# A change to a kernel

A Trainium2 kernel in Tile for eight cores. Each change is traced through the code before it is run; then its result is given, and at the end why.

## The inputs

From the reference program:

~~~python
D_MODEL = 1024
BATCH = 1
SEQ = 128
DEPTH = 1
DEC_BATCH = 1
DEC_SEQ = 1024
PAST_LEN = 128
GRID_W = 64
N_HEADS = 16
HEAD_DIM = 64
D_RWKV = N_HEADS * HEAD_DIM
D_CONV = D_MODEL
CONV_W = 3
D_DECAY_LORA = 64
D_AAA_LORA = 64
D_GATE_LORA = 128
D_FF = 4 * D_MODEL
N_BRANCH = 2
D_IN_PROJ = 3 * D_RWKV + 2 * D_DECAY_LORA + 2 * D_AAA_LORA + D_GATE_LORA + 3 * D_CONV + N_BRANCH * D_MODEL
EPS = 1e-6
LNX_EPS = 64e-5
kernel_name = 'bidir_rwkv7_shortconv_flow_step'
_drawn_inputs = setup_float32
def setup_float32(seed: int = 0) -> dict:
    key = jax.random.key(0)
    ks = jax.random.split(key, 32)
    def nrm(i, shape, scale):
        return scale * jax.random.normal(ks[i], shape, dtype=jnp.float32)
    st_shape = (DEC_BATCH, DEPTH, N_HEADS, HEAD_DIM, HEAD_DIM)
    return {
        'x_prompt': nrm(0, (BATCH, SEQ, D_MODEL), 1.0),
        'x_sample': nrm(1, (DEC_BATCH, DEC_SEQ, D_MODEL), 1.0),
        'state_rwkv_fwd': nrm(2, st_shape, 0.5),
        'state_rwkv_bwd': nrm(3, st_shape, 0.5),
        'c': nrm(4, (DEC_BATCH, D_MODEL), 1.0),
        'c_ctx': nrm(5, (D_MODEL,), 1.0),
        'norm1_g': 1.0 + nrm(6, (DEPTH, D_MODEL), 0.05),
        'norm2_g': 1.0 + nrm(7, (DEPTH, D_MODEL), 0.05),
        'w_ada': nrm(8, (DEPTH, D_MODEL, 6 * D_MODEL), 0.5 * D_MODEL ** -0.5),
        'b_ada': nrm(9, (DEPTH, 6 * D_MODEL), 0.02),
        'w_in': nrm(10, (DEPTH, D_MODEL, D_IN_PROJ), D_MODEL ** -0.5),
        'w0': -1.0 + nrm(11, (DEPTH, 2, D_RWKV), 0.3),
        'w2': nrm(12, (DEPTH, 2, D_DECAY_LORA, D_RWKV), 0.1),
        'a0': nrm(13, (DEPTH, 2, D_RWKV), 0.1),
        'a2': nrm(14, (DEPTH, 2, D_AAA_LORA, D_RWKV), 0.5 * D_AAA_LORA ** -0.5),
        'g2': nrm(15, (DEPTH, D_GATE_LORA, D_RWKV), D_GATE_LORA ** -0.5),
        'k_k': 0.85 + nrm(16, (DEPTH, D_RWKV), 0.05),
        'k_a': 1.0 + nrm(17, (DEPTH, D_RWKV), 0.05),
        'r_k': nrm(18, (DEPTH, N_HEADS, HEAD_DIM), 0.1),
        'lnx_w': 1.0 + nrm(19, (DEPTH, D_RWKV), 0.05),
        'lnx_b': nrm(20, (DEPTH, D_RWKV), 0.02),
        'conv_w': nrm(21, (DEPTH, CONV_W, D_CONV), CONV_W ** -0.5),
        'w_pa': nrm(22, (DEPTH, D_RWKV, D_MODEL), D_RWKV ** -0.5),
        'w_pb': nrm(23, (DEPTH, D_CONV, D_MODEL), D_CONV ** -0.5),
        'w_o': nrm(24, (DEPTH, D_MODEL, D_MODEL), D_MODEL ** -0.5),
        'w_ff1': nrm(25, (DEPTH, D_MODEL, D_FF), D_MODEL ** -0.5),
        'w_ff2': nrm(26, (DEPTH, D_FF, D_MODEL), D_FF ** -0.5),
        'final_norm_g': 1.0 + nrm(27, (D_MODEL,), 0.05),
    }
def setup_float32(seed=0):
    import zlib
    import numpy as np
    out = dict(_drawn_inputs(seed))
    spreads = {}
    factors = {'state_rwkv_fwd': 8.0,
     'state_rwkv_bwd': 8.0,
     'k_k': 22.925,
     'lnx_w': 8.0,
     'lnx_b': 42.744,
     'norm2_g': 3.048}
    for name, (base, spread) in spreads.items():
        noise = np.random.default_rng([zlib.crc32(name.encode()), seed]).standard_normal(out[name].shape)
        drawn = base * np.exp(spread * noise) if base else spread * noise
        out[name] = __import__('jax').numpy.asarray(drawn.astype(out[name].dtype))
    for name, factor in factors.items():
        out[name] = (out[name] * factor).astype(out[name].dtype)
    return out
def setup_inputs():
    return {k: jnp.asarray(v).astype(jnp.bfloat16) for k, v in setup_float32(0).items()}
~~~

## The kernel

This version passes the check below. Parts that the changes do not touch are left out, as marked.

~~~python
import math
from contextlib import ExitStack
import ml_dtypes
import numpy as np
from concourse import bass, mybir
from concourse.kernels.custom_comms.mesh import (
    tile_mesh_allgather_device,
    tile_mesh_alltoall_device,
)
BF = mybir.dt.bfloat16
F32 = mybir.dt.float32
AF = mybir.ActivationFunctionType
ALU = mybir.AluOpType
GROUPS = [list(range(8))]
AXES = ("core_a", "core_b", "hbm")
C0 = 0.5 * math.exp(-0.5)
# ... lines 17 to 24 stand in the diff
        "b_ada": (None, AXES),
        "w0": (None, None, AXES),
        "w2": (None, None, None, AXES),
        "a0": (None, None, AXES),
        "a2": (None, None, None, AXES),
        "g2": (None, None, AXES),
        "k_k": (None, AXES),
        "k_a": (None, AXES),
        "r_k": (None, AXES, None),
        "lnx_w": (None, AXES),
        "lnx_b": (None, AXES),
        "conv_w": (None, None, AXES),
    }
def _constants():
    i = np.arange(64)
    row, col = np.meshgrid(i, i, indexing="ij")
    parts, where, at = [], {}, 0
# ... lines 42 to 48 left out
    put("ident", np.eye(128))
# ... lines 50 to 65 left out
def kernel(tc, ins, outs):
# ... lines 67 to 69 left out
    with es:
        main = es.enter_context(tc.sbuf_pool(name="main", bufs=1))
        class Region:
            def __init__(self, lo, hi):
                self.at, self.hi = lo, hi
            def tile(self, shape, dt, name):
                n = int(np.prod(shape[1:])) * (4 if dt == F32 else 2)
                n = (n + 31) // 32 * 32
                t = main.tile(shape, dt, name=name, tag=name, offset=self.at)
                self.at += n
                assert self.at <= self.hi, (name, self.at, self.hi)
                return t
        A0, B0, C0_, P0, END = 0, 65536, 65536 + 49152, 65536 + 49152 + 65536, 212800
        sb = Region(P0, END)
        se = Region(A0, B0)
        sx = Region(B0, C0_)
        pz = es.enter_context(tc.psum_pool(name="pz", bufs=2))
# ... lines 87 to 90 left out
        def wps(shape, dt=F32):
            return pw.tile(shape, dt, tag="w", name="wps")
        def cps(shape, dt=F32):
            return pc.tile(shape, dt, tag="c", name="cps")
        pid = sync.partition_id()
        cnp, cw = _constants()
        cdram = nc.inline_tensor(cnp, name="consts")
        cst = sb.tile([128, cnp.shape[1]], BF, name="cst")
        def K(name):
# ... lines 100 to 106 stand in the diff
        epsl = sb.tile([128, 1], F32, name="epsl")
# ... lines 108 to 117 stand in the diff
        start = ExitStack()
        start.enter_context(tc.manual_schedule(engines={ET_.SP, ET_.PE, ET_.DVE, ET_.Activation}))
        zero = se.tile([128, 512], BF, name="zero")
        dve.memset(zero[:], 0.0)
        for _ in range(10):
            pwarm = zps([128, 512])
            pe.matmul(pwarm[:], lhsT=zero[:, 0:128], rhs=zero[:], start=True, stop=True)
        dve.memset(eps6[:], 1e-6)
# ... lines 126 to 134 stand in the diff
        def vload(eng, half, name, ap, n):
            eng.dma_start(out=vrow[half][at[half] : at[half] + n, :], in_=ap)
            rows[name] = 32 * half + at[half]
            at[half] += n
        def by128(ap):
            return ap.rearrange("(a b) -> a b", b=128)
        w2s = sb.tile([128, 128], BF, name="w2s")
        a2s = sb.tile([128, 128], BF, name="a2s")
        g2s = sb.tile([128, 128], BF, name="g2s")
        stl = sb.tile([128, 2, 64], BF, name="stl")
# ... lines 145 to 196 stand in the diff
            pe.transpose(pv[:, 0:n], vrow[half][:, :], ident[0:n, 0:n])
            dve.tensor_copy(vec[:, 32 * half : 32 * half + n], pv[:, 0:n])
# ... lines 199 to 205 stand in the diff
        dve.tensor_tensor(
            out=sc[:].rearrange("p k c -> p c k"),
            in0=cth[:].rearrange("p (c k) -> p c k", c=2),
            in1=vec[:, 0:16].rearrange("p (c k) -> p c k", c=2),
            op=ALU.mult,
        )
        pm = zps([128, 6, 2])
        for t in range(6):
            for kt in range(8):
# ... lines 215 to 240 stand in the diff
        sh1, sc1, gt1, sh2, sc2, gt2 = [modall[:, 8 * j : 8 * j + 8, :] for j in range(6)]
        m1 = sb.tile([128, 8, 2], F32, name="m1")
        m2 = sb.tile([128, 8, 2], F32, name="m2")
        g1h = sb.tile([128, 8, 2], F32, name="g1h")
        dve.scalar_tensor_tensor(out=m1[:], in0=sc1, scalar=1.0, in1=V("g1", 0, 8).unsqueeze(2).to_broadcast([128, 8, 2]), op0=ALU.add, op1=ALU.mult)
        tok = [slice(0, 128), slice(128, 144)]
        def modulate(eng, out, in_, kt, s):
            if eng is act:
# ... lines 249 to 267 stand in the diff
        lo_at = sb.at
        loall = sb.tile([128, 8, 3, 144], BF, name="loall")
        def low_rank():
            pl = wps([128, 3, 144])
            for j in range(3):
# ... lines 273 to 280 stand in the diff
                loall[:].rearrange("p r j t -> p r (j t)"),
                lo[:].rearrange("p j t -> p (j t)"),
                "R p f -> S p R f",
                replica_groups=GROUPS,
            )
            dve.tensor_copy(wz[3][:, 0, 0:1], lo[:, 2, 0:1])
# ... lines 287 to 301 stand in the diff
        kT = r_base.tile([128, 1152], BF, name="kT")
        kkn = r_base.tile([128, 1152], BF, name="kkn")
        vT = r_base.tile([128, 1152], BF, name="vT")
        upad = r_conv.tile([128, 16, 66], BF, name="upad")
        ppad = r_conv.tile([128, 130], BF, name="ppad")
        cvo = r_conv.tile([128, 1152], BF, name="cvo")
        kk0 = r_kk.tile([128, 1152], BF, name="kk0")
        kks = r_kk.tile([128, 1152], BF, name="kks")
# ... lines 310 to 322 stand in the diff
        cgs = r_hi.tile([128, 8, 3, 144], BF, name="cgs")
        kds_at = r_hi.at
        kds = r_hi.tile([128, 1152], BF, name="kds")
        gout = r_hi.tile([128, 1152], BF, name="gout")
        ccz = sb.tile([128, 1152], BF, name="ccz")
        cgr_at = sb.at
        cgr = sb.tile([128, 8, 3, 144], BF, name="cgr")
        xa_at = sb.at
        xa = sb.tile([128, 8, 144], BF, name="xa")
        xar = sb.tile([128, 8, 144], BF, name="xar")
        Pm = Region(B0 + 18432, B0 + 18432 + 6144).tile([128, 36, 64], BF, name="Pm")
# ... lines 334 to 350 left out
        def zpieces(g, evac):
            def piece(r0, n):
                ps = zps([128, 2, 144])
                for kt in range(8):
                    pe.matmul(ps[:], lhsT=wz[g][:, kt, :], rhs=xall[:, r0 : r0 + n, kt, :], start=kt == 0, stop=kt == 7)
                evac(r0, n, ps)
            return [lambda r0=r0: piece(r0, 2) for r0 in (0, 2, 4, 6)]
        def sview(t, r0, n):
            a = r0 * 128 + (128 if r0 >= 4 else 0)
            return t[:, a : a + n * 128].rearrange("p (r t) -> p r t", r=n)
        def pview(t, r0, n):
            return t[:, 512 + r0 * 16 : 512 + (r0 + n) * 16].rearrange("p (r t) -> p r t", r=n)
        def ev_copy(dst):
            def ev(r0, n, ps):
                act.activation(sview(dst, r0, n), ps[:, 0:n, 0:128], AF.Copy)
                act.activation(pview(dst, r0, n), ps[:, 0:n, 128:144], AF.Copy)
            return ev
        tanhs = []
        def ev_copy_dve(dst):
            def ev(r0, n, ps):
                dve.tensor_copy(sview(dst, r0, n), ps[:, 0:n, 0:128])
                dve.tensor_copy(pview(dst, r0, n), ps[:, 0:n, 128:144])
            return ev
        def ev_gate(j):
            def ev(r0, n, ps):
                tanhs.append(act.activation(cgs[:, r0 : r0 + n, j, :], ps[:, 0:n, :], AF.Tanh, scale=0.5))
            return ev
        def ev_u(r0, n, ps):
            dve.tensor_tensor(out=sview(ccz, r0, n), in0=ps[:, 0:n, 0:128], in1=sview(ccz, r0, n), op=ALU.mult)
            dve.tensor_tensor(out=pview(ccz, r0, n), in0=ps[:, 0:n, 128:144], in1=pview(ccz, r0, n), op=ALU.mult)
        def ev_cb(r0, n, ps):
            dve.tensor_tensor(out=cgs[:, r0 : r0 + n, 0, 0:128], in0=ps[:, 0:n, 0:128], in1=sview(cvo, r0, n), op=ALU.mult)
            dve.tensor_tensor(out=cgs[:, r0 : r0 + n, 0, 128:144], in0=ps[:, 0:n, 128:144], in1=pview(cvo, r0, n), op=ALU.mult)
# ... lines 384 to 390 left out
        def conv_tap(j):
# ... lines 392 to 397 left out
            dve.tensor_tensor(out=cvo[:], in0=cvo[:], in1=kds[:], op=ALU.add)
        def w3(name):
            return ins[name][0].rearrange("(a p) m -> p a m", p=128)
        wpb = Region(C0_ - 16384, C0_).tile([128, 8, 1024], BF, name="wpb")
        wpa = Region(B0, B0 + 16384).tile([128, 8, 1024], BF, name="wpa")
        wo = Region(B0 + 16384, B0 + 32768).tile([128, 8, 1024], BF, name="wo")
        wf1 = [Region(A0 + 8192 * kt, B0).tile([128, 4096], BF, name=f"wf1_{kt}") for kt in range(8)]
        wf2 = [Region(C0_ + 8192 * i, P0).tile([128, 4, 1024], BF, name=f"wf2_{i}") for i in range(8)]
        def mm1152(lhsT, rhs_sample, rhs_prompt):
            for i in range(2):
                a = wps([128, 512])
                pe.matmul(a[:], lhsT=lhsT, rhs=rhs_sample(i), start=True, stop=True)
                yield a, slice(640 * i, 640 * i + 512)
            b = wps([128, 128])
# ... lines 412 to 420 left out
                loall[rows_, :, j, 128:144],
            )
        hw0 = sb.tile([128, 4], F32, name="hw0")
        dve.tensor_scalar(out=hw0[:, 0:2], in0=V("w0", 0, 2), scalar1=0.5, scalar2=None, op0=ALU.mult)
        dve.tensor_scalar(out=hw0[:, 2:4], in0=V("a0", 0, 2), scalar1=0.5, scalar2=None, op0=ALU.mult)
        kah = sb.tile([128, 2], F32, name="kah")
        dve.tensor_scalar(out=kah[:, 0:1], in0=V("k_a"), scalar1=0.5, scalar2=None, op0=ALU.mult)
        dve.tensor_scalar(out=kah[:, 1:2], in0=V("k_a"), scalar1=-0.5, scalar2=1.0, op0=ALU.mult, op1=ALU.add)
# ... lines 429 to 454 stand in the diff
            dve.tensor_tensor(out=AR[d][:, :, 0, :], in0=ch(kkn), in1=ET[:, :, o : o + 64], op=ALU.mult)
            dve.tensor_tensor(out=Bc[d][:], in0=ch(bch), in1=EN[:], op=ALU.mult)
            dve.tensor_tensor(out=AR[d][:, :, 1, :], in0=ch(rT), in1=ET[:, :, 1:65], op=ALU.mult)
            dve.tensor_tensor(out=Kc[d][:], in0=ch(kd[d]), in1=EN[:], op=ALU.mult)
        halfspan = [[(0, 10, 0), (20, 28, 10)], [(10, 20, 8), (28, 36, 0)]]
        unit = [None] * 36
        uof = {}
# ... lines 462 to 476 left out
        def st_AM(u, n, part):
            d, c0 = unit[u]
            src = (Bc, Kc)[part][d]
            p = wps([128, 4, 2, 64])
# ... lines 481 to 486 left out
            else:
                act.activation(out, p[:, 0:n, :, :], AF.Copy)
# ... lines 489 to 491 left out
        def st_T(u0, u1):
            n = u1 - u0
            d, s0 = unit[u0]
            p = wps([128, 2, 5, 64], BF)
            for i in range(n):
                for j, src in ((0, Bc[d]), (1, Kc[d])):
                    for h in range(2):
                        q = quad(h)
                        pe.transpose(p[q, j, i, :], src[q, s0 + i, :], ident[q, q])
            dve.tensor_copy(BK[:, :, u0:u1, :], p[:, :, 0:n, :])
            p2 = wps([128, 5, 64], BF)
            for i in range(n):
                for h in range(2):
                    q = quad(h)
                    pe.transpose(p2[q, i, :], AR[d][q, s0 + i, 0, :], ident[q, q])
            act.activation(At[:, u0:u1, :], p2[:, 0:n, :], AF.Copy)
        def st_Z0(a, b):
# ... lines 509 to 511 left out
            dve.tensor_tensor(out=Zm[:, a:b, :], in0=Zm[:, a:b, :], in1=K("eye2").unsqueeze(1).to_broadcast([128, n, 64]), op=ALU.add)
        def st_X0(u0, u1):
            n = u1 - u0
            p = wps([128, 5, 64], BF)
            for i in range(n):
                for h in range(2):
                    q = quad(h)
                    pe.transpose(p[q, i, :], Zm[q, u0 + i, :], ident[q, q])
            act.activation(Xm[:, u0:u1, :], p[:, 0:n, :], AF.Copy)
# ... lines 521 to 526 left out
        def st_P(u0, u1, m):
            d = unit[u0][0]
            n = u1 - u0
            p = wps([128, 5, 32])
# ... lines 531 to 541 left out
        def st_XZ(u0, u1, m):
            d = unit[u0][0]
            n = u1 - u0
            last = m == LEVELS[-1]
            pz_ = wps([128, 5, 32])
# ... lines 547 to 549 left out
            if not last:
                px = wps([128, 5, 32])
                pairmm(lambda q: px[q, 0:n, :], lambda q: ident[q, q], lambda q: half(Xm[q, u0:u1, :], m, d), True, False)
# ... lines 553 to 555 left out
                act.activation(half(Xm[:, u0:u1, :], m, d), blocks(px[:, 0:n, :], m), AF.Copy)
# ... lines 557 to 559 left out
            dve.tensor_tensor(out=zc, in0=blocks(pz_[:, 0:n, :], m), in1=zc, op=ALU.add)
        def st_AkV(u0, u1):
            n = u1 - u0
            p = wps([128, 5, 64])
# ... lines 564 to 566 left out
            act.activation(AkV[:, u0:u1, :], p[:, 0:n, :], AF.Copy)
        def st_GH(u0, u1):
            n = u1 - u0
            p = wps([128, 5, 64])
# ... lines 571 to 573 left out
            act.activation(Gt[:, u0:u1, :], p[:, 0:n, :], AF.Copy, scale=-1.0)
            p2 = wps([128, 5, 64])
# ... lines 576 to 578 left out
            act.activation(Hm[:, u0:u1, :], p2[:, 0:n, :], AF.Copy)
        def st_MN(u0, u1):
            n = u1 - u0
            p = wps([128, 5, 64])
# ... lines 583 to 585 left out
            dve.tensor_tensor(out=MT[:, u0:u1, :], in0=p[:, 0:n, :], in1=K("eye2").unsqueeze(1).to_broadcast([128, n, 64]), op=ALU.add)
            p2 = wps([128, 5, 64])
# ... lines 588 to 592 left out
        def st_RG(u0, u1):
            n = u1 - u0
            d, s0 = unit[u0]
            p = wps([128, 5, 64])
            pairmm(lambda q: p[q, 0:n, :], lambda q: ident[q, q], lambda q: AR[d][q, s0 : s0 + n, 1, :], True, False)
# ... lines 598 to 600 left out
            act.activation(RG[:, u0:u1, :], p[:, 0:n, :], AF.Copy)
        def bonus_in():
            dve.tensor_tensor(out=kds[:], in0=kd[0][:], in1=kd[1][:], op=ALU.add)
            dve.tensor_tensor(out=kds[:], in0=kds[:], in1=rT[:], op=ALU.mult)
            dve.tensor_scalar(out=kds[:], in0=kds[:], scalar1=V("r_k"), scalar2=None, op0=ALU.mult)
# ... lines 606 to 608 left out
        def do_gout():
            for p, s in mm1152(g2s[:], lambda i: loall[:, 4 * i : 4 * i + 4, 2, 0:128], loall[:, :, 2, 128:144]):
                act.activation(gout[:, s], p[:], AF.Copy)
        def vtm():
            for c0 in (0, 10):
                p = wps([128, 8, 64])
                for c in range(c0, c0 + 8):
                    pairmm(lambda q: p[q, c - c0, :], lambda q: ch(vT)[q, c, :], lambda q: K("proj")[q, q])
                act.activation(Vt[:, c0 : c0 + 8, :], p[:], AF.Copy)
            p = wps([128, 2, 64], BF)
            for c in (8, 9):
                for h in range(2):
                    q = quad(h)
                    pe.transpose(p[q, c - 8, :], ch(vT)[q, c, :], ident[q, q])
            dve.tensor_copy(Vt[:, 8:10, :], p[:])
        def chain(d, c, s_in, s_out):
# ... lines 625 to 627 left out
            dve.scalar_tensor_tensor(out=s_out, in0=p[:], scalar=PC[:, u : u + 1], in1=Nm[:, u, :], op0=ALU.mult, op1=ALU.add)
        def state_in(d, c):
            if c < 16:
                return sst[:, c if d == 0 else 15 - c, d, :]
            first = 16 + d
            return None if c == first else Nm[:, uc(d, first), :]
        def run_y(tag, chunks, views, gviews):
            n = len(chunks)
            w = n * 64
            p = wps([128, 8, 64])
# ... lines 638 to 655 left out
            if not centred:
                wkv = r_ln.tile([128, w], BF, name=f"wkv{tag}")
                act.activation(wkv[:], py, AF.Copy)
                yield
                pj = wps([128, 512])
                pe.matmul(pj[:, 0:w], lhsT=K("proj"), rhs=wkv[:], start=True, stop=True)
                py = pj[:, 0:w]
            act.activation(ysq[:], py, AF.Square)
            yield
            pv_ = wps([128, 512])
            pe.matmul(pv_[:, 0:w], lhsT=K("blk"), rhs=ysq[:], start=True, stop=True)
            with tc.issue_after(third.ins):
                act.activation(lrs[:], pv_[:, 0:w], AF.Ln, bias=epsl[:], scale=1.0 / 64)
            act.activation(lrs[:], lrs[:], AF.Exp, scale=-0.5)
# ... lines 670 to 672 left out
            eng.tensor_scalar(out=yc[:], in0=yc[:], scalar1=V("lw"), scalar2=V("lb"), op0=ALU.mult, op1=ALU.add)
            y3 = yc[:].rearrange("p (a t) -> p a t", a=len(views))
            for a, (sl, o) in enumerate(zip(views, gviews)):
                eng.tensor_tensor(out=y3[:, a, :], in0=y3[:, a, :], in1=bon[:, sl], op=ALU.add)
# ... lines 677 to 684 left out
        def new_states():
            pst = cps([128, 2, 64], BF)
            for d in range(2):
                for h in range(2):
                    q = quad(h)
                    pe.transpose(pst[q, d, :], sst[q, 19, d, :], ident[q, q])
            r_so = Region(kds_at, kds_at + 2304)
# ... lines 692 to 694 left out
            tile_mesh_allgather_device(
                tc, sog[:].rearrange("p r d k -> p r (d k)"), so[:].rearrange("p d k -> p (d k)"), "R p f -> S p R f", replica_groups=GROUPS
# ... lines 697 to 703 left out
        def pb_steps():
            for j0, n in ((0, 3), (3, 3), (6, 2)):
                ps = zps([128, 3, 144])
                for j in range(j0, j0 + n):
                    for kt in range(8):
                        pe.matmul(ps[:, j - j0, :], lhsT=wpb[:, kt, j * 128 : j * 128 + 128], rhs=cgr[:, kt, 0, :], start=kt == 0, stop=kt == 7)
                        if kt % 2:
                            yield
                dve.scalar_tensor_tensor(out=tb[:, j0 : j0 + n, :], in0=cgr[:, j0 : j0 + n, 2, :], scalar=1.0, in1=ps[:, 0:n, :], op0=ALU.add, op1=ALU.mult)
        def run(pieces):
# ... lines 714 to 724 stand in the diff
            for p, s in mmflat(K("blk"), kks):
                with tc.issue_after(second.ins):
# ... lines 727 to 735 stand in the diff
            prep_c(0)
            zc = zpieces(3, ev_copy(ccz)) + zpieces(6, ev_gate(1))
# ... lines 738 to 744 stand in the diff
            prep_c(1)
            st_Z0(0, 10)
            bonus_in()
            run(zc[0:2])
            st_T(0, 5)
            st_T(5, 10)
            run(zc[2:4])
            run(am(20, 28, 0) + am(20, 28, 1))
            run(zc[4:6])
            st_X0(0, 5)
            st_X0(5, 10)
            run(am(10, 20, 0))
            run(zc[6:])
            st_Z0(10, 20)
            run(am(10, 20, 1))
            st_T(10, 15)
            st_T(15, 20)
            def levels(groups, fill):
                for m in LEVELS:
                    for g in groups:
                        st_P(*g, m)
                    if fill:
                        run(fill.pop(0))
                    for g in groups:
                        st_XZ(*g, m)
                    if fill:
                        run(fill.pop(0))
                for f in fill:
                    run(f)
# ... lines 774 to 777 left out
            zg = zpieces(7, ev_gate(2)) + zpieces(4, ev_u)
            run(of(st_X0, *early[2:]))
# ... lines 780 to 794 left out
            with tc.issue_after(tanhs[-1].ins):
                third = act.preload_act_table_set(ln_exp)
            more = zpieces(5, ev_cb)
            p0 = cps([128, 2, 64])
            for d in range(2):
                pairmm(lambda q: p0[q, d, :], lambda q: stl[q, d, :], lambda q: K("proj")[q, q])
# ... lines 801 to 809 left out
            f1 = ins["w_ff1"][0].rearrange("(a p) m -> p a m", p=128)
# ... lines 811 to 814 left out
            def gates_out():
                tile_mesh_alltoall_device(
                    tc, cgr[:].rearrange("p r j t -> p r (j t)"), cgs[:].rearrange("p r j t -> p r (j t)"), replica_groups=GROUPS
# ... lines 818 to 839 left out
            run(of(st_GH, *later[0:2]) + of(st_MN, *later[0:2]) + steps(7) + of(st_GH, *later[2:4]) + steps(8) + of(st_MN, *later[2:4]))
# ... lines 841 to 850 left out
            def chunk_out(r0, r1):
                return xa[:, r0:r1, 0:128]
# ... lines 853 to 875 left out
            tile_mesh_alltoall_device(tc, xar[:], xa[:], replica_groups=GROUPS)
# ... lines 877 to 882 left out
        r_cg = Region(cgr_at, cgr_at + 6912)
        r_xa = Region(xa_at, xa_at + 2304)
        r_sq = Region(xa_at + 2304, xa_at + 4608)
        sh2b = sb.tile([128, 8, 2], BF, name="sh2b")
        dve.tensor_copy(sh2b[:], sh2)
        r_pa = Region(B0, B0 + 16384)
        r_o = Region(B0 + 16384, B0 + 32768)
        r_pb = Region(B0 + 32768, B0 + 49152)
        def proj(w, rhs, nk, ncol, ev):
            for j0 in range(0, ncol, 3):
# ... lines 893 to 897 left out
                ev(j0, n, ps[:, 0:n, :])
        def ev_a(j0, n, ps):
            dve.scalar_tensor_tensor(out=mT[:, j0 : j0 + n, :], in0=cgr[:, j0 : j0 + n, 1, :], scalar=1.0, in1=ps, op0=ALU.add, op1=ALU.mult)
            dve.tensor_tensor(out=mT[:, j0 : j0 + n, :], in0=mT[:, j0 : j0 + n, :], in1=tb[:, j0 : j0 + n, :], op=ALU.add)
# ... lines 902 to 904 left out
        def resid(dst, base, gate, then):
            def ev(j0, n, ps):
                for j in range(n):
                    for s in range(2):
                        dve.scalar_tensor_tensor(out=dst[:, j0 + j, tok[s]], in0=ps[:, j, tok[s]], scalar=gate[:, j0 + j, s : s + 1], in1=base[:, j0 + j, tok[s]], op0=ALU.mult, op1=ALU.add)
                act.activation(sq[:, j0 : j0 + n, :], dst[:, j0 : j0 + n, :], AF.Square)
                then(j0, n)
            return ev
        def rownorm(dst):
# ... lines 914 to 916 left out
            act.activation(dst[:], ps[:], AF.Ln, bias=eps6[:], scale=1.0 / 1024)
            act.activation(dst[:], dst[:], AF.Exp, scale=-0.5)
        y1 = r_cg.tile([128, 8, 144], BF, name="y1")
        def scaled(j0, n):
            for j in range(j0, j0 + n):
                act.activation(y1[:, j, tok[0]], x1[:, j, tok[0]], AF.Copy, scale=m2[:, j, 0:1])
                pool.tensor_scalar(out=y1[:, j, tok[1]], in0=x1[:, j, tok[1]], scalar1=m2[:, j, 1:2], scalar2=None, op0=ALU.mult)
        proj(lambda kt: wo[:, kt, :], lambda kt: mT[:, kt, :], 8, 8, resid(x1, xT, g1h, scaled))
# ... lines 925 to 927 left out
        for k0 in (0, 4):
            ks = slice(k0, k0 + 4)
            dve.tensor_tensor(out=xn2[:, ks, :], in0=y1[:, ks, :], in1=rs2[:].unsqueeze(1).to_broadcast([128, 4, 144]), op=ALU.mult)
            for s in range(2):
                v = xn2[:, ks, tok[s]]
                dve.tensor_tensor(out=v, in0=v, in1=sh2b[:, ks, s : s + 1].to_broadcast([128, 4, (128, 16)[s]]), op=ALU.add)
# ... lines 934 to 941 left out
        r_out = Region(A0, B0)
# ... lines 943 to 951 left out
        with tc.collective(replica_groups=GROUPS, shared_outs=[ysg[:], ypg[:], rsg[:]], sems=3) as cc:
            s_y, s_p, s_r = cc.sems
            sent = []
            def piece_out(j0, n):
                for j in range(j0, j0 + n):
                    act.activation(yT[:, j, :], x2[:, j, :], AF.Copy, scale=V("fng", j))
                po = wps([128, 4, 128], BF)
                for j in range(n):
                    pe.transpose(po[:, j, :], yT[:, j0 + j, 0:128], ident)
                cols = slice(128 * j0, 128 * (j0 + n))
                dve.tensor_copy(ys[:, cols], po[:, 0:n, :].rearrange("p k t -> p (k t)"))
                sent.append(cc.remote_dma_broadcast_einops(ysg[:, :, cols], ys[:, cols], remote_sem=s_y, repeat="R p f -> S p R f"))
# ... lines 964 to 969 left out
            act.activation(rsc[:], ps[:, 0:1], AF.Ln, bias=eps6[:], scale=1.0 / 1024)
            act.activation(rsc[:], rsc[:], AF.Exp, scale=-0.5)
            i_r = cc.remote_dma_broadcast_einops(rsg[:], rsc[:], remote_sem=s_r, repeat="R p f -> S p (R f)")
            act.activation(rsp[:], ps[:, 16:32], AF.Ln, bias=eps6[:], scale=1.0 / 1024)
            act.activation(rsp[:], rsp[:], AF.Exp, scale=-0.5)
            dve.tensor_tensor(out=yp[:], in0=yT[:, :, 128:144], in1=rsp[:].unsqueeze(1).to_broadcast([128, 8, 16]), op=ALU.mult)
            i_p = cc.remote_dma_broadcast_einops(
                ypg[:].rearrange("p r k t -> p r (k t)"), yp[:].rearrange("p k t -> p (k t)"), remote_sem=s_p, repeat="R p f -> S p R f"
            )
            cc.wait_inc(s_y, sum(sent), acquire=[ysg[:]])
            cc.wait_inc(s_r, i_r, acquire=[rsg[:]])
            cc.wait_inc(s_p, i_p, acquire=[ypg[:]])
        for r in range(8):
            sc_ = rsg[:, r : r + 1]
            if r % 3 == 2:
                act.activation(yo[:, r, :], ysg[:, r, :], AF.Copy, scale=sc_)
# ... lines 986 to 989 left out
        po2 = wps([128, 8, 128], BF)
        for kt in range(8):
            pe.transpose(po2[:, kt, :], ypk[:, kt, :, :].rearrange("p r t -> p (r t)"), ident)
        act.activation(yps[:], po2[:].rearrange("p k t -> p (k t)"), AF.Copy)
        sync.dma_start(out=outs[0][0], in_=yps[:])
~~~

## The check

Each version is built for the chip and then run in the instruction-level simulator with its race detector on. The run must end, and the outputs must be finite and agree with the reference within bounds. A version can fail by a data race, a semaphore race, a deadlock, NaN or inf, wrong values, a read of memory that it has not written, or a refusal by the build. The simulator fills memory that was never written with NaN and refuses most reads of bytes that still belong to an earlier tile. Tile gives a tile its slot at its first write; tiles of one tag take their slots in the order in which the code first writes them, while other ready work may be reordered; a deadlock over slots is found when the kernel is built.

## Change 1, to the kernel above

~~~diff
--- before.py
+++ after.py
@@ -17,8 +17,6 @@
 LEVELS = (2, 4, 8, 16, 32)
 def input_shard_spec():
     return {
-        "x_prompt": (None, AXES, None),
-        "x_sample": (None, AXES, None),
         "state_rwkv_fwd": (None, None, AXES, None, None),
         "state_rwkv_bwd": (None, None, AXES, None, None),
         "w_ada": (None, None, AXES),
@@ -100,7 +98,6 @@
             a, n = cw[name]
             return cst[:, a : a + n]
         xs = se.tile([128, 1024], BF, name="xs")
-        xp = se.tile([16, 1024], BF, name="xp")
         vrow = [sb.tile([n, 128], BF, name=f"vrow{i}") for i, n in enumerate((22, 36))]
         vec = sb.tile([128, 72], F32, name="vec")
         eps6 = sb.tile([128, 1], F32, name="eps6")
@@ -108,10 +105,11 @@
         xT = sb.tile([128, 8, 144], BF, name="xT")
         modall = sb.tile([128, 48, 2], F32, name="modall")
         fng = sb.tile([128, 8], F32, name="fng")
+        xpb = se.tile([128, 1024], BF, name="xpb")
+        xp = se.tile([16, 1024], BF, name="xp")
         wada = se.tile([128, 8, 768], BF, name="wada")
         wlo = se.tile([128, 8, 384], BF, name="wlo")
         xall = sx.tile([128, 8, 8, 144], BF, name="xall")
-        xhT = se.tile([128, 8, 144], BF, name="xhT")
         xno = se.tile([128, 8, 144], BF, name="xno")
         wz = [(sx if g < 7 else sb).tile([128, 8, 128], BF, name=f"wz{g}") for g in range(8)]
         ET_ = mybir.EngineType
@@ -126,9 +124,7 @@
         dve.memset(epsl[:], 64e-5)
         ln_exp = "natural_log_exp_and_others"
         first = act.preload_act_table_set(ln_exp)
-        sync.dma_start(out=xs[:], in_=ins["x_sample"][0])
-        act.dma_start(out=xp[:], in_=ins["x_prompt"][0])
-        sync.dma_start(out=cst[:], in_=cdram[:, :])
+        sync.dma_start(out=cst[:, 0:128], in_=cdram[:, 0:128])
         w_in3 = ins["w_in"][0].rearrange("(a p) m -> p a m", p=128)
         rows = {}
         at = [0, 0]
@@ -145,52 +141,35 @@
         vload(sync, 0, "c", by128(ins["c"][0]), 8)
         vload(pool, 0, "cx", by128(ins["c_ctx"][:]), 8)
         vload(act, 0, "b_ada", by128(ins["b_ada"][0]), 6)
-        sync.dma_start(out=wada[:], in_=ins["w_ada"][0].rearrange("(a p) m -> p a m", p=128))
-        vload(sync, 1, "g1", by128(ins["norm1_g"][0]), 8)
-        vload(sync, 1, "g2n", by128(ins["norm2_g"][0]), 8)
-        vload(sync, 1, "fng", by128(ins["final_norm_g"][:]), 8)
-        vload(sync, 1, "w0", ins["w0"][0], 2)
-        vload(sync, 1, "a0", ins["a0"][0], 2)
-        vload(sync, 1, "k_k", ins["k_k"][:, :], 1)
-        vload(sync, 1, "k_a", ins["k_a"][:, :], 1)
-        vload(sync, 1, "r_k", ins["r_k"][:].rearrange("o h k -> o (h k)"), 1)
+        wa = ins["w_ada"][0].rearrange("(a p) m -> p a m", p=128)
+        for h in range(2):
+            sync.dma_start(out=wada[:, :, 384 * h : 384 * h + 384], in_=wa[:, :, 384 * h : 384 * h + 384])
+        sync.dma_start(out=xs[:], in_=ins["x_sample"][0, bass.ds(pid * 128, 128), :])
+        sync.dma_start(out=xpb[:], in_=ins["x_prompt"][0])
+        sync.dma_start(out=xp[:], in_=ins["x_prompt"][0, bass.ds(pid * 16, 16), :])
+        vload(act, 1, "g1", by128(ins["norm1_g"][0]), 8)
+        vload(act, 1, "g2n", by128(ins["norm2_g"][0]), 8)
+        vload(act, 1, "fng", by128(ins["final_norm_g"][:]), 8)
+        vload(act, 1, "w0", ins["w0"][0], 2)
+        vload(act, 1, "a0", ins["a0"][0], 2)
+        vload(pool, 1, "k_k", ins["k_k"][:, :], 1)
+        vload(pool, 1, "k_a", ins["k_a"][:, :], 1)
+        vload(pool, 1, "r_k", ins["r_k"][:].rearrange("o h k -> o (h k)"), 1)
         vload(sync, 1, "lw", ins["lnx_w"][:, :], 1)
         vload(sync, 1, "lb", ins["lnx_b"][:, :], 1)
         vload(sync, 1, "cw", ins["conv_w"][0], 3)
-        sync.dma_start(out=w2s[:], in_=ins["w2"][0].rearrange("d l m -> (d l) m"))
-        sync.dma_start(out=a2s[:], in_=ins["a2"][0].rearrange("d l m -> (d l) m"))
-        sync.dma_start(out=g2s[:], in_=ins["g2"][0])
-        sync.dma_start(out=stl[:, 0, :], in_=ins["state_rwkv_fwd"][0, 0].rearrange("h v k -> (h v) k"))
-        sync.dma_start(out=stl[:, 1, :], in_=ins["state_rwkv_bwd"][0, 0].rearrange("h v k -> (h v) k"))
+        sync.dma_start(out=wlo[:], in_=w_in3[:, :, 3072:3456])
         def V(name, i=0, n=1):
             return vec[:, rows[name] + i : rows[name] + i + n]
         ident = K("ident")
-        ss = sb.tile([128, 2], F32, name="ss")
+        ss = sb.tile([128, 3], F32, name="ss")
         junk = se.tile([128, 1024], BF, name="junk")
-        junk2 = se.tile([16, 1024], BF, name="junk2")
-        dve.memset(ss[:], 1.0)
-        act.activation(junk[:], xs[:], AF.Square, accum_out=ss[:, 0:1])
-        dve.scalar_tensor_tensor(out=junk2[:], in0=xp[:], scalar=1.0, in1=xp[:], op0=ALU.mult, op1=ALU.mult, accum_out=ss[0:16, 1:2])
-        rs = sb.tile([128, 2], F32, name="rs")
-        with tc.issue_after(first.ins):
-            act.activation(rs[:], ss[:], AF.Ln, bias=eps6[:], scale=1.0 / 1024)
-        act.activation(rs[:], rs[:], AF.Exp, scale=-0.5)
         xsn = se.tile([128, 1024], BF, name="xsn")
         xpn = se.tile([16, 1024], BF, name="xpn")
-        dve.tensor_scalar(out=xsn[:], in0=xs[:], scalar1=rs[:, 0:1], scalar2=None, op0=ALU.mult)
-        dve.tensor_scalar(out=xpn[:], in0=xp[:], scalar1=rs[0:16, 1:2], scalar2=None, op0=ALU.mult)
-        def xpose(dst, a, b):
-            for k0 in (0, 4):
-                pt = wps([128, 4, 256], BF)
-                for k in range(4):
-                    kt = k0 + k
-                    pe.transpose(pt[:, k, 0:128], a[:, kt * 128 : kt * 128 + 128], ident)
-                    pe.transpose(pt[:, k, 128:144], b[:, kt * 128 : kt * 128 + 128], ident[0:16, 0:16])
-                if k0:
-                    act.activation(dst[:, k0 : k0 + 4, :], pt[:, :, 0:144], AF.Copy)
-                else:
-                    dve.tensor_copy(dst[:, k0 : k0 + 4, :], pt[:, :, 0:144])
-        xpose(xhT, xsn, xpn)
+        xb = se.tile([128, 8, 1024], BF, name="xb")
+        rs = sb.tile([128, 3], F32, name="rs")
+        rsall = sb.tile([128, 8], F32, name="rsall")
+        dve.memset(ss[:], 1.0)
         def vec_in(half):
             n = (22, 36)[half]
             pv = zps([128, 64], BF)
@@ -199,7 +178,8 @@
         vec_in(0)
         cth = sb.tile([128, 16], F32, name="cth")
         dve.tensor_scalar(out=cth[:], in0=vec[:, 0:16], scalar1=-1.0, scalar2=80.0, op0=ALU.mult, op1=ALU.min)
-        act.activation(cth[:], cth[:], AF.Exp)
+        with tc.issue_after(first.ins):
+            act.activation(cth[:], cth[:], AF.Exp)
         dve.tensor_scalar(out=cth[:], in0=cth[:], scalar1=1.0, scalar2=None, op0=ALU.add)
         dve.reciprocal(cth[:], cth[:])
         sc = sb.tile([128, 8, 2], BF, name="sc")
@@ -215,26 +195,37 @@
                 pe.matmul(pm[:, t, :], lhsT=wada[:, kt, t * 128 : t * 128 + 128], rhs=sc[:, kt, :], start=kt == 0, stop=kt == 7)
         mown = sb.tile([128, 6, 2], F32, name="mown")
         dve.tensor_tensor(out=mown[:], in0=pm[:], in1=V("b_ada", 0, 6).unsqueeze(2).to_broadcast([128, 6, 2]), op=ALU.add)
-        with tc.collective(replica_groups=GROUPS, shared_outs=[xall[:], modall[:]], sems=2) as cc:
+        act.activation(junk[:], xs[:], AF.Square, accum_out=ss[:, 0:1])
+        act.activation(xsn[:], xpb[:], AF.Square, accum_out=ss[:, 2:3])
+        dve.scalar_tensor_tensor(out=xpn[:], in0=xp[:], scalar=1.0, in1=xp[:], op0=ALU.mult, op1=ALU.mult, accum_out=ss[0:16, 1:2])
+        act.activation(rs[:], ss[:], AF.Ln, bias=eps6[:], scale=1.0 / 1024)
+        act.activation(rs[:], rs[:], AF.Exp, scale=-0.5)
+        act.preload_act_table_set("exp_and_others")
+        with tc.collective(replica_groups=GROUPS, shared_outs=[modall[:], rsall[:]], sems=2) as cc:
             r0, r1 = cc.sems
-            ix = sum(
-                cc.remote_dma_broadcast_einops(xall[:, :, k0 : k0 + 4, :], xhT[:, k0 : k0 + 4, :], remote_sem=r0, repeat="R p k t -> S p R k t")
-                for k0 in (0, 4)
+            im = cc.remote_dma_broadcast_einops(
+                modall[:].rearrange("p (r t) c -> p r (t c)", r=8), mown[:].rearrange("p t c -> p (t c)"), remote_sem=r0, repeat="R p f -> S p R f"
             )
-            im = cc.remote_dma_broadcast_einops(
-                modall[:].rearrange("p (r t) c -> p r (t c)", r=8), mown[:].rearrange("p t c -> p (t c)"), remote_sem=r1, repeat="R p f -> S p R f"
-            )
-            cc.wait_inc(r0, ix, acquire=[xall[:]])
-            cc.wait_inc(r1, im, acquire=[modall[:]])
+            ir = cc.remote_dma_broadcast_einops(rsall[:], rs[:, 0:1], remote_sem=r1, repeat="R p f -> S p (R f)")
+            cc.wait_inc(r0, im, acquire=[modall[:]])
+            cc.wait_inc(r1, ir, acquire=[rsall[:]])
         zbase = [0, 1024, 2048, 4480, 5504, 3456, 6528, 7552]
-        dve.tensor_copy(wlo[:, 0, 0:2], mown[:, 0, :])
         def wzload(g):
             sync.dma_start(out=wz[g][:], in_=w_in3[:, :, bass.ds(pid * 128 + zbase[g], 128)])
-        sync.dma_start(out=wlo[:], in_=w_in3[:, :, 3072:3456])
-        for g in (1, 0, 2):
-            wzload(g)
+        dve.tensor_copy(wz[1][:, 0, 0:2], mown[:, 0, :])
+        wzload(1)
+        for b in range(8):
+            sync.dma_start(out=xb[:, b, :], in_=ins["x_sample"][0, b * 128 : b * 128 + 128, :])
+            if b == 3:
+                wzload(0)
+                sync.dma_start(out=w2s[:], in_=ins["w2"][0].rearrange("d l m -> (d l) m"))
+                sync.dma_start(out=a2s[:], in_=ins["a2"][0].rearrange("d l m -> (d l) m"))
+        sync.dma_start(out=cst[:, 128:], in_=cdram[:, 128:])
+        wzload(2)
+        sync.dma_start(out=g2s[:], in_=ins["g2"][0])
+        sync.dma_start(out=stl[:, 0, :], in_=ins["state_rwkv_fwd"][0, 0].rearrange("h v k -> (h v) k"))
+        sync.dma_start(out=stl[:, 1, :], in_=ins["state_rwkv_bwd"][0, 0].rearrange("h v k -> (h v) k"))
         vec_in(1)
-        xpose(xT, xs, xp)
         start.close()
         order_sp = ExitStack()
         order_sp.enter_context(tc.manual_schedule(engines={ET_.SP}))
@@ -249,19 +240,43 @@
                 act.activation(out, in_, AF.Identity, scale=m1[:, kt, s : s + 1], bias=sh1[:, kt, s : s + 1])
             else:
                 eng.tensor_scalar(out=out, in0=in_, scalar1=m1[:, kt, s : s + 1], scalar2=sh1[:, kt, s : s + 1], op0=ALU.mult, op1=ALU.add)
-        def mod_all(r0, r1):
+        dve.tensor_scalar(out=xsn[:], in0=xs[:], scalar1=rs[:, 0:1], scalar2=None, op0=ALU.mult)
+        dve.tensor_scalar(out=xpn[:], in0=xp[:], scalar1=rs[0:16, 1:2], scalar2=None, op0=ALU.mult)
+        dve.tensor_scalar(out=xpb[:], in0=xpb[:], scalar1=rs[:, 2:3], scalar2=None, op0=ALU.mult)
+        def xpose(a, b, ev):
+            for k0 in (0, 4):
+                pt = wps([128, 4, 256], BF)
+                for k in range(4):
+                    kt = k0 + k
+                    pe.transpose(pt[:, k, 0:128], a[:, kt * 128 : kt * 128 + 128], ident)
+                    pe.transpose(pt[:, k, 128:144], b[:, kt * 128 : kt * 128 + 128], ident[0:16, 0:16])
+                ev(k0, pt)
+        def ev_own(k0, pt):
+            for k in range(4):
+                for s in range(2):
+                    modulate(act if s == 0 and k % 2 else dve, xno[:, k0 + k, tok[s]], pt[:, k, tok[s]], k0 + k, s)
+        def ev_raw(k0, pt):
+            if k0:
+                act.activation(xT[:, k0 : k0 + 4, :], pt[:, :, 0:144], AF.Copy)
+            else:
+                dve.tensor_copy(xT[:, k0 : k0 + 4, :], pt[:, :, 0:144])
+        def x_prompt():
+            pt = wps([128, 8, 128], BF)
             for kt in range(8):
-                v = xall[:, r0:r1, kt, tok[0]]
-                modulate((dve, act, dve, act, dve, act, dve, pool)[kt], v, v, kt, 0)
-                if r0 == 0:
-                    v = xall[:, :, kt, tok[1]]
-                    modulate(dve, v, v, kt, 1)
-        for kt in range(8):
-            for s in range(2):
-                modulate(act if s == 0 and kt >= 4 else dve, xno[:, kt, tok[s]], xhT[:, kt, tok[s]], kt, s)
-        mod_all(0, 3)
-        mod_all(3, 6)
-        mod_all(6, 8)
+                pe.transpose(pt[:, kt, :], xpb[:, kt * 128 : kt * 128 + 128], ident)
+            for kt in range(8):
+                modulate(dve, xall[:, :, kt, tok[1]], pt[:, kt, :].rearrange("p (r t) -> p r t", r=8), kt, 1)
+        def x_pair(r0):
+            for r in (r0, r0 + 1):
+                (dve if r % 2 == 0 else pool).tensor_scalar(out=xb[:, r, :], in0=xb[:, r, :], scalar1=rsall[:, r : r + 1], scalar2=None, op0=ALU.mult)
+            for k0 in (0, 4):
+                pt = wps([128, 4, 2, 128], BF)
+                for k in range(4):
+                    for i in range(2):
+                        kt = k0 + k
+                        pe.transpose(pt[:, k, i, :], xb[:, r0 + i, kt * 128 : kt * 128 + 128], ident)
+                for k in range(4):
+                    modulate((dve, act, dve, act, dve, act, dve, dve)[k0 + k], xall[:, r0 : r0 + 2, k0 + k, tok[0]], pt[:, k, :, :], k0 + k, 0)
         dve.scalar_tensor_tensor(out=m2[:], in0=sc2, scalar=1.0, in1=V("g2n", 0, 8).unsqueeze(2).to_broadcast([128, 8, 2]), op0=ALU.add, op1=ALU.mult)
         dve.tensor_scalar(out=g1h[:], in0=gt1, scalar1=0.5, scalar2=None, op0=ALU.mult)
         lo = sb.tile([128, 3, 144], BF, name="lo")
@@ -273,8 +288,8 @@
                 for kt in range(8):
                     pe.matmul(pl[:, j, :], lhsT=wlo[:, kt, j * 128 : j * 128 + 128], rhs=xno[:, kt, :], start=kt == 0, stop=kt == 7)
             act.activation(lo[:, 0, :], pl[:, 0, :], AF.Tanh)
+            act.activation(lo[:, 2, :], pl[:, 2, :], AF.Tanh, scale=0.5)
             dve.tensor_copy(lo[:, 1, :], pl[:, 1, :])
-            last = act.activation(lo[:, 2, :], pl[:, 2, :], AF.Tanh, scale=0.5)
             dve.tensor_scalar(out=lo[:, 2, :], in0=lo[:, 2, :], scalar1=0.5, scalar2=0.5, op0=ALU.mult, op1=ALU.add)
             tile_mesh_allgather_device(
                 tc,
@@ -287,15 +302,16 @@
             for g in (3, 6, 7, 4, 5):
                 wzload(g)
             sync.dma_start(out=wpb[:], in_=w3("w_pb"))
-            return last
         r_base = Region(A0, A0 + 9216)
         r_conv = Region(A0, A0 + 9216)
         r_kk = Region(A0 + 9216, A0 + 18432)
         r_kk2 = Region(A0 + 9216, A0 + 18432)
-        r_bk = Region(A0 + 18432, A0 + 27648)
+        r_bk = Region(A0 + 18432, A0 + 23040)
+        r_bk1 = Region(A0 + 23040, A0 + 27808)
+        r_th1 = Region(A0 + 23040, A0 + 27808)
         r_ln = Region(A0 + 9216, A0 + 24576)
-        r_prep = Region(A0 + 27648, A0 + 51200)
-        r_hi = Region(A0 + 51200, B0)
+        r_prep = Region(A0 + 27808, A0 + 51264)
+        r_hi = Region(A0 + 51264, B0)
         r_lo = Region(lo_at, lo_at + 6912)
         sm = Region(C0_, P0)
         rT = r_base.tile([128, 1152], BF, name="rT")
@@ -310,13 +326,15 @@
         lnt = r_kk.tile([128, 1152], F32, name="lnt")
         At = r_kk2.tile([128, 36, 64], BF, name="At")
         Kc = [r_kk2.tile([128, 18, 64], BF, name=f"Kc{d}") for d in range(2)]
-        Bc = [r_bk.tile([128, 18, 64], BF, name=f"Bc{d}") for d in range(2)]
-        kd = [r_bk.tile([128, 1152], BF, name=f"kd{d}") for d in range(2)]
-        th1 = r_prep.tile([128, 18, 66], F32, name="th1")
+        Bc, kd = [None, None], [None, None]
+        for d, r in ((0, r_bk), (1, r_bk1)):
+            Bc[d] = r.tile([128, 18, 64], BF, name=f"Bc{d}")
+            kd[d] = r.tile([128, 1152], BF, name=f"kd{d}")
+        th1 = [r_prep.tile([128, 18, 66], F32, name="th10"), r_th1.tile([128, 18, 66], F32, name="th11")]
+        tha = [r_prep.tile([128, 1152], BF, name=f"tha{d}") for d in range(2)]
         cs = r_prep.tile([128, 18, 66], F32, name="cs")
         ET = r_prep.tile([128, 18, 66], BF, name="ET")
         EN = r_prep.tile([128, 18, 64], BF, name="EN")
-        tha = r_prep.tile([128, 1152], BF, name="tha")
         ag = r_prep.tile([128, 1152], BF, name="ag")
         bch = r_prep.tile([128, 1152], BF, name="bch")
         smk = r_hi.tile([128, 18, 66], BF, name="smk")
@@ -429,26 +447,26 @@
         pool.memset(smk[:], 1.0)
         pool.memset(smk[:, :, 0:1], 0.0)
         pool.memset(smk[:, :, 65:66], 0.0)
-        pool.memset(th1[:, :, 0:1], 0.0)
-        pool.memset(th1[:, :, 65:66], 0.0)
         pool.memset(Pm[:], 0.0)
         def lora_act(d):
             for p, s in lora_mm(w2s, d, 0):
-                act.activation(th1[:, s.start // 64 : s.stop // 64, 1:65], p[:].rearrange("p (c t) -> p c t", t=64), AF.Tanh, bias=hw0[:, d : d + 1], scale=0.5)
+                act.activation(th1[d][:, s.start // 64 : s.stop // 64, 1:65], p[:].rearrange("p (c t) -> p c t", t=64), AF.Tanh, bias=hw0[:, d : d + 1], scale=0.5)
             for p, s in lora_mm(a2s, d, 1):
-                act.activation(tha[:, s], p[:], AF.Tanh, bias=hw0[:, 2 + d : 3 + d], scale=0.5)
+                last = act.activation(tha[d][:, s], p[:], AF.Tanh, bias=hw0[:, 2 + d : 3 + d], scale=0.5)
+            return last
         def prep_a(d):
-            dve.tensor_scalar(out=th1[:, :, 1:65], in0=th1[:, :, 1:65], scalar1=1.0, scalar2=None, op0=ALU.add)
+            t = th1[d]
+            dve.tensor_scalar(out=t[:, :, 1:65], in0=t[:, :, 1:65], scalar1=1.0, scalar2=None, op0=ALU.add)
             f = lambda t: t[:].rearrange("p c t -> p (c t)")[:, :: (1 if d == 0 else -1)]
-            dve.tensor_tensor_scan(out=f(cs), data0=f(smk), data1=f(th1), initial=0.0, op0=ALU.mult, op1=ALU.add)
+            dve.tensor_tensor_scan(out=f(cs), data0=f(smk), data1=f(t), initial=0.0, op0=ALU.mult, op1=ALU.add)
             act.activation(ET[:], cs[:], AF.Exp, scale=-C0)
             act.activation(EN[:], cs[:, :, 1:65], AF.Exp, scale=C0)
             for u0, u1, s0 in halfspan[d]:
                 act.activation(PC[:, u0:u1], cs[:, s0 : s0 + u1 - u0, 64 if d == 0 else 1], AF.Exp, scale=-C0)
         def prep_b(d):
-            dve.tensor_scalar(out=ag[:], in0=tha[:], scalar1=kah[:, 0:1], scalar2=kah[:, 1:2], op0=ALU.mult, op1=ALU.add)
+            dve.tensor_scalar(out=ag[:], in0=tha[d][:], scalar1=kah[:, 0:1], scalar2=kah[:, 1:2], op0=ALU.mult, op1=ALU.add)
             dve.tensor_tensor(out=kd[d][:], in0=kT[:], in1=ag[:], op=ALU.mult)
-            dve.tensor_scalar(out=ag[:], in0=tha[:], scalar1=0.5, scalar2=0.5, op0=ALU.mult, op1=ALU.add)
+            dve.tensor_scalar(out=ag[:], in0=tha[d][:], scalar1=0.5, scalar2=0.5, op0=ALU.mult, op1=ALU.add)
         def prep_c(d):
             o = 2 * d
             dve.tensor_tensor(out=bch[:], in0=kkn[:], in1=ag[:], op=ALU.mult)
@@ -714,11 +732,24 @@
             for p in pieces:
                 p()
         with tc.manual_schedule(engines={mybir.EngineType.PE}):
-            lo_tanh = low_rank()
-            run(zpieces(1, ev_copy(kT)))
+            xpose(xsn, xpn, ev_own)
+            x_prompt()
+            low_rank()
+            for d in range(2):
+                pool.memset(th1[d][:, :, 0:1], 0.0)
+                pool.memset(th1[d][:, :, 65:66], 0.0)
+            zk = zpieces(1, ev_copy(kT))
+            for i in range(4):
+                x_pair(2 * i)
+                zk[i]()
+            xpose(xs, xp, ev_raw)
+            zr = zpieces(0, ev_copy_dve(rT))
+            lora_act(0)
+            zr.pop(0)()
             dve.tensor_scalar(out=kk0[:], in0=kT[:], scalar1=V("k_k"), scalar2=None, op0=ALU.mult)
             act.activation(kks[:], kT[:], AF.Square, scale=V("k_k"))
-            zr = zpieces(0, ev_copy_dve(rT))
+            lo_tanh = lora_act(1)
+            prep_a(0)
             zr.pop(0)()
             with tc.issue_after(lo_tanh.ins):
                 second = act.preload_act_table_set(ln_exp)
@@ -727,9 +758,6 @@
                     act.activation(lnt[:, s], p[:], AF.Ln)
             act.activation(lnt[:], lnt[:], AF.Exp, scale=-0.5)
             dve.scalar_tensor_tensor(out=kkn[:], in0=lnt[:], scalar=1e6, in1=kk0[:], op0=ALU.min, op1=ALU.mult)
-            zr.pop(0)()
-            lora_act(0)
-            prep_a(0)
             prep_b(0)
             run(zr)
             run(zpieces(2, ev_copy(vT)))
@@ -738,7 +766,6 @@
             zc.pop(0)()
             vtm()
             run(am(0, 10, 0))
-            lora_act(1)
             prep_a(1)
             run(am(0, 10, 1))
             prep_b(1)
~~~

### Trace

1. Hunks in order.
   - Sharding: `x_prompt`, `x_sample` lose their shards and arrive whole.
   - Region `se`: `xpb` added, `xp` moved behind it, `xhT` removed, `junk2` removed, `xb` (16384 B) added.
   - Loads: `cst` split at column 128, `wada` in two halves, `xs`/`xp` at `pid` offsets, the vector loads spread over queues, `wlo` earlier.
   - Norms: `ss`, `rs` get 3 columns, `rsall` is new; the transpose block leaves the start.
   - Collective: shares `modall`, `rsall` on two semaphores instead of `xall`, `modall`.
   - SP order: `wz[1]`, eight `xb` rows, `wz[0]`, constants, `wz[2]`, states.
   - Modulation: `mod_all` becomes `xpose`/`x_prompt`/`x_pair`, through `wps` banks.
   - Layout of A0: `r_bk1` and `r_th1` share bytes, `th1` and `tha` doubled, `r_prep` and `r_hi` shifted.
   - Main block: new PE order, `lora_act(1)` earlier, `th1` border memsets moved.

2. `se` offsets, in order of the `tile` calls, each rounded to 32 B: `xs` 0–2048; `xpb` 2048–4096; `xp` 4096–6144 (1024 bf16 per partition); `wada` 6144–18432; `wlo` –24576; `xno` –26880; `zero` –27904; `junk` –29952; `xsn` –32000; `xpn` –34048; `xb` 34048–50432. `B0` is 65536, so this fits.

3. Do the new overlay regions fit? `th1` is 18·66·4 = 4752, padded 4768; 23040+4768 = 27808, the exact end of `r_th1`. `r_bk1` needs 4608. `r_prep`: 4768 + 2·2304 + 4768 + 2400 + 3·2304 = 23456, and 27808+23456 = 51264, exact. `r_hi`: 2400+6912+2304+2304 = 13920 of 14272. `sb` grows by 32 B (`rsall`), a small amount. Space is sufficient.

4. Are the new names written before they are read? `rsall` is filled by the broadcast and acquired with `cc.wait_inc(r1, ir, acquire=[rsall[:]])`. `ss` is memset to 1.0 before its three accumulators, which covers the partitions above 16 of column 1. `xsn` holds discarded squares first and is rewritten by `dve.tensor_scalar(out=xsn[:], in0=xs[:], ...)`; Tile orders that write after write. `modall` waits on `r0` with `im`. The semaphores are distinct, one per transfer. Nothing is left unwritten here.

5. Does the dropped `xall` broadcast leave a hole? `x_pair(0,2,4,6)` writes `xall[:, r0:r0+2, kt, tok[0]]` for all `kt`, and `x_prompt` writes `xall[:, :, kt, tok[1]]`. Together they cover all 8×8×144. Every read `xall[:, r0:r0+n]` in `zk[i]` follows `x_pair(2*i)` in the code. Covered.

6. New operands: bf16 transposes into `wps([128, 8, 128], BF)` are 2048 B, one bank; the `(4,2,128)` and `(4,256)` forms are also 2048 B. DVE and ACT read PSUM; `pool` only touches `xb` in SBUF, which suits the Trainium skill's PSUM page, where GpSimd has no PSUM access. Legal.

7. Which overlay tiles land on `se` tiles that are still needed? `r_base` starts at 0: `rT` 0–2304, `kT` 2304–4608, `kkn` 4608–6912, `vT` 6912–9216.
   - `rT` covers `xs` and 256 B of `xpb`. It is first written by `zr.pop(0)()`, after `xpose(xs, xp, ev_raw)` in the code. In order.
   - `tha[0]`, at 32576–34880, meets `xpn` and `xb`; it is written in `lora_act(0)`, after all four `x_pair` calls. In order.
   - `th1[1]`, at 23040–27808, meets `wlo`, `xno`, `zero`, whose last reads are in `low_rank()` or before. In order.
   - `kT` covers `xpb` 2304–4096 and `xp` 4096–4608, a 512 B overlap with `xp`.

8. Who reads `xp` last? `xpose(xs, xp, ev_raw)`, through `pe.transpose(pt[:, k, 128:144], b[:, ...])`. Who writes `kT` first? `zk[0]()`, by `act.activation(sview(dst, r0, n), ps[...], AF.Copy)`. The code reads:
   `for i in range(4): x_pair(2 * i); zk[i]()` and only then `xpose(xs, xp, ev_raw)`.
   So `kT` is first written while `xp` is still to be read. Before the change, `xpose(xT, xs, xp)` stood in the start block, ahead of every `kT` write.

9. Can the scheduler reorder around this? The block is `with tc.manual_schedule(engines={mybir.EngineType.PE})`: PE keeps code order. Run it:
   - i=0: `zk[0]` matmuls take `zps` slot 0 of `bufs=2`. Its evacuation needs the slot of `kT`, which waits for `xp`'s release, that is for the raw transposes.
   - i=1: `zk[1]` takes slot 1; its evacuation also writes `kT` and waits.
   - i=2: `x_pair(4)` runs on `wps`; `zk[2]` needs a `zps` slot, freed only by `zk[0]`'s or `zk[1]`'s evacuation. PE stops here.
   - `xpose(xs, xp, ev_raw)` stands behind `zk[2]` and `zk[3]` on PE, so `xp` is never released.
   The cycle is `zk[2]` matmul → `zk[0]` copy → `kT` slot → `xp` release → raw transposes → `zk[2]`.

10. Could a finer view escape it? By bytes, piece r0=0 writes columns 0–256 and 512–544, r0=2 256–512, r0=4 640–896 (ending at byte 4096), and only r0=6, columns 896–1152, touches `xp`. If space were tracked per access, only the last copy would wait and PE could go on. But a tile gets its slot whole at its first write, so `zk[0]`'s copy already needs all of 2304–4608. The escape does not hold. The body of `zps` is left out; the printed `pz` has `bufs=2` and its sibling helpers use one tag each.

11. Remaining places: `kd[1]`/`Bc[1]` over `th1[1]` come after `prep_a(1)`, which reads `th1[1]` last. `Pm` over `wz[0..2]` is untouched, on an engine that may be reordered. `cst[:, 0:128]` assumes `ident` is the first constant; the lines before `put("ident", ...)` are left out.

12. Ranking: the only fault found is the slot cycle of steps 8–9, which follows from the fixed PE order on every schedule. The forecast is that the build finds a deadlock over the space of `kT` and `xp`, before any value is computed.

Verdict before the run: it deadlocks (chance of passing: 10 in 100).

### Result

The version deadlocked.

~~~text
concourse.bass_interp.DeadlockException: Deadlock detected!
Tile Pm_335 (needed by I-376, InstMemset from kernel.py::450) is waiting for a slot of tag 'Pm' (without tag= or offset=, a tile's tag is its name) of pool 'main' (bufs=1); live tiles on the bytes of that tag's free slots: wz0_124, wz1_125, wz2_126.
Tile kT_302 (needed by I-515, InstActivation from kernel.py::383) is waiting for a slot of tag 'kT' (without tag= or offset=, a tile's tag is its name) of pool 'main' (bufs=1); live tiles on the bytes of that tag's free slots: xp_119.
Tile zps_584 (needed by I-585, InstMatmult from kernel.py::373) is waiting for a slot of tag 'z' of pool 'pz' (bufs=2); all of that tag's slots are held by zps_506, zps_545.
If the tiles on a line above must be live at the same time, raise bufs= for their tag or give some of them another tag.
If tiles on the same bytes must be live at the same time, give one of them other bytes, for example with offset= or a larger ring window.
Core 0, ins I-516, InstActivation from kernel.py::384 deadlocked waiting for instruction I-515, InstActivation from kernel.py::383 to start in instruction I-516
Core 0, ins I-555, InstActivation from kernel.py::384 deadlocked waiting for instruction I-554, InstActivation from kernel.py::383 to start in instruction I-555
Core 0, ins I-586, InstMatmult from kernel.py::373 deadlocked waiting for instruction I-585, InstMatmult from kernel.py::373 to start in instruction I-586
Core 0, ins I-587, InstMatmult from kernel.py::373 deadlocked waiting for instruction I-586, InstMatmult from kernel.py::373 to start in instruction I-587
Core 0, ins I-593, InstActivation from kernel.py::383 deadlocked waiting for instruction I-592, InstMatmult from concourse/ker
~~~

## Trying a fix

Steps 8 and 9 already found this cycle. In the message, kT_302 waits for xp_119, and zps_584 waits for zps_506 and zps_545. A repair must put the raw transposes ahead of `zk[0]()`; moving the call costs no bytes, unlike moving `xp`.

~~~diff
--- before.py
+++ after.py
@@ -739,9 +739,9 @@
                 pool.memset(th1[d][:, :, 0:1], 0.0)
                 pool.memset(th1[d][:, :, 65:66], 0.0)
+            xpose(xs, xp, ev_raw)
             zk = zpieces(1, ev_copy(kT))
             for i in range(4):
                 x_pair(2 * i)
                 zk[i]()
-            xpose(xs, xp, ev_raw)
             zr = zpieces(0, ev_copy_dve(rT))
             lora_act(0)
~~~

The last reads of `xp` and `xpb` now precede the first `kT` matmul on PE, so the slot frees without either `zps` bank. `xT` lies in `sb`, under no overlay, and space totals stay equal. The risk is a fault in code the first run never reached: the shared bytes of `th1[1]` and `kd[1]`, table sets under the earlier `lora_act(1)`, or `ident` outside the first 128 constants. None shows in the printed lines, so passing is likelier. Chance of passing: 77 in 100.

The patched version passed the check.

The run confirms that the raw transposes ahead of the `kT` pieces remove the deadlock and that no second fault appears in the check; the patched version was not run on a chip. The patch cures the fault and gives up only the raw transposes' late place on PE. The first try's "unlike moving `xp`" is false on bytes: `se` ends at 50432 of 65536, and a swap inside it costs none. Its "must" is too strict as well: by the printed order, raw transposes ahead of `zk[2]()`, while the two `zps` slots still suffice, or `xp` on bytes clear of `kT`, would also break this cycle. Neither was run.

## Why change 1 failed

A tile takes its slot whole at its first write, and `Region` tiles that overlap wait for the last use of those written earlier on their bytes. So a copy that fills only columns of `kT` below `xp` still waits for `xp`. The wait becomes a cycle because `manual_schedule` fixes PE's printed order and the two pieces that wait for `kT` hold both `zps` slots, so PE stops at `zk[2]` ahead of the raw transposes.

The check's text gives the rule on the first write. The message bears out the wait over shared bytes: it names `xp_119` as the live tile on the bytes of `kT`.

On a chip. The build stops while the instructions are being ordered, so no program exists and nothing reaches a chip.

The trace in hindsight. Steps 8 and 9 decided it. Step 10 rightly rejected the per-byte escape. Its column lists leave out the prompt columns 544–640 of the pieces after r0=0, which end at byte 3584; the rest recounts.

Step 1 misorders the SP loads: `wzload(0)`, with `w2s` and `a2s`, is issued at `b == 3`, after four of the `xb` loads and not after all eight. The verdict does not rest on it.

Step 6 is false in "`pool` only touches `xb` in SBUF": it also reads `rsall` there as `scalar1` and memsets the `th1` borders. Its conclusion, no PSUM operand on pool, stands.

Step 9 rested on the left-out body of `zps`; the message settles that, naming the tag, its pool and `bufs=2`. Step 11 left the position of `ident` in `cst` to unprinted lines; the patched version keeps that line and passes.

To carry over. When a change reorders work on a manually scheduled engine or moves tiles at fixed offsets, look for a tile whose last read stands behind the first write of a later tile on its bytes. That order alone is only a wait. It is a deadlock when the read in turn depends on that write, as here through the pool slots that the stalled evacuations hold, so count those slots up to the read.
